# A change to a kernel

A Trainium2 kernel in raw Bass. Each change is traced through the code before it is run; then its result is given, and at the end why.

## The inputs

From the reference program:

~~~python
D_MODEL = 1024
BATCH = 1
SEQ = 512
DEPTH = 1
D_MIX = D_MODEL
HEAD_DIM = 64
N_Q_HEADS = 8
N_KV_HEADS = 2
Q_PER_KV = N_Q_HEADS // N_KV_HEADS
D_ATTN = N_Q_HEADS * HEAD_DIM
D_CONV = D_MIX - D_ATTN
CONV_WIDTH = 31
WINDOW = 128
BLOCK = 128
N_BUCKETS = 32
MAX_EXACT = N_BUCKETS // 2
MAX_DISTANCE = 128
D_FF = int(math.ceil(8 * D_MODEL / 3 / 256) * 256)
EPS = 1e-6
D_Q = N_Q_HEADS * HEAD_DIM
D_KV = N_KV_HEADS * HEAD_DIM
D_IN = D_Q + 2 * D_KV + 2 * D_CONV
A_GROUPS = 4
A_GROUP_DIM = 128
A_WIDTH = A_GROUPS * A_GROUP_DIM
CHUNK = 128
N_HEADS = 4
HEAD_DIM_2 = 128
B_WIDTH = N_HEADS * HEAD_DIM_2
KV_LATENT = 256
ROT_DIM = HEAD_DIM_2 // 4
IDX_HEADS = 4
IDX_DIM = 64
IDX_ROT = IDX_DIM // 4
TOPK_MAX = 256
Q_BLOCK = 128
ROPE_THETA = 500000.0
N_BRANCHES = 2
PEER_HEADS = 8
PEER_KEY_DIM = 256
PEER_HALF = PEER_KEY_DIM // 2
N_KEYS = 128
N_EXPERTS = N_KEYS * N_KEYS
PEER_TOPK = 16
PEER_BLOCK = 128
IN_WIDTH = sum(SPLITS)
_drawn_inputs = setup_inputs
def setup_inputs(seed=0):
    out = dict(first_inputs(seed))
    for name, value in second_inputs(seed + 1).items():
        if name != "x":
            out[name + "_2"] = value
    return out
def setup_inputs(seed=0):
    import zlib
    import numpy as np
    out = dict(_drawn_inputs(seed))
    spreads = {}
    factors = {'conv_ln_b': 3.159,
     'attn_sinks': 7.174,
     'norm1_g_2': 5.615,
     'v_norm_g_2': 25.198,
     'v_norm_b_2': 24.584,
     'spatial_b_2': 2.785,
     'kv_norm_g_2': 8.0,
     'q_norm_g_2': 8.0,
     'k_norm_g_2': 8.0,
     'norm2_g_2': 56.396}
    for name, (base, spread) in spreads.items():
        noise = np.random.default_rng([zlib.crc32(name.encode()), seed]).standard_normal(out[name].shape)
        drawn = base * np.exp(spread * noise) if base else spread * noise
        out[name] = __import__('jax').numpy.asarray(drawn.astype(out[name].dtype))
    for name, factor in factors.items():
        out[name] = (out[name] * factor).astype(out[name].dtype)
    return out
~~~

## The kernel

This version passes the check below. Parts that the changes do not touch are left out, as marked.

~~~python
import math
from contextlib import ExitStack
import numpy as np
import concourse.bass as bass
from concourse import mybir
F32 = mybir.dt.float32
F32R = mybir.dt.float32r
I32 = mybir.dt.int32
U32 = mybir.dt.uint32
ALU = mybir.AluOpType
ACT = mybir.ActivationFunctionType
AX_X = mybir.AxisListType.X
# ... lines 13 to 74 left out
    after = min(slot, GATE_UPS) + max(min(slot, ups) - GATE_UPS, 0) * 8 // 5
# ... lines 76 to 93 left out
def block_pair_kernel(nc, A, onehot_rows, inv_freq, out):
    ctx = ExitStack()
    with ctx:
# ... lines 97 to 117 left out
        unit_at = {}
        def unit(key, k, n, parts):
            unit_at[key] = len(units)
# ... lines 121 to 125 left out
        for c in range(CC):
            for name, first in (("cg", QT + 2 + CC), ("ca", QT + 2)):
# ... lines 128 to 136 left out
        for c in range(2):
            unit(("pw", c), CC, 2 * P, [(0, A["w_conv_pw"][c])])
# ... lines 139 to 148 left out
        for n, name in ((2, "ci"), (1, "qn"), (0, "vn")):
            for j in range(4):
                unit((name, j), 2, 512, [(0, A["w_in_2_vqc"][n][:, 2 * j:2 * j + 2, :])])
            if name == "ci":
                unit(("kw", 0), KD, 68, [(0, A["w_in_2_kw"][0])])
                for c in range(4):
                    unit(("u2", c), KD, P, [(0, A["w_in_2_u"][c])])
        for c in range(16):
            unit(("gt", c), KD, P, [(0, A["w_in_2_gates"][c])])
        for c in range(4):
            unit(("wa", c), 4, 2 * P, [(0, A["w_a_out_2"][c])])
            unit(("wb", c), 4, 2 * P, [(0, A["w_b_out_2"][c])])
# ... lines 161 to 329 left out
        LOW_BY_DVE = unit_at[("u", FIRST_GATE_UP)]
        BESIDE_TAPS = range(unit_at[("cg", 2)], unit_at[("q", 3)] + 1)
# ... lines 332 to 343 left out
        def _(pe):
# ... lines 345 to 352 left out
            def full(last, *key):
                last.then_inc(s(f"full{number[key] % 8}"), 1)
            def split(out, wh, wl, xh, xl, first, last, begins=False):
# ... lines 356 to 359 left out
                return pe.matmul(out, wl, xh, start=False, stop=last)
            def unit_views(key):
                u = unit_at[key]
# ... lines 363 to 365 left out
            def project(key, out, k0=0, col=0, cols=P, first=True, last=True, x0=0, ready=None, tokens=T):
                wh, wl = unit_views(key)
                n = units[unit_at[key]][0]
                for k in range(n):
                    if ready:
                        pe.wait_ge(s(ready[0]), ready[1] + k + 1)
                    mm = split(out, wh[:, k, col:col + cols], wl[:, k, col:col + cols], XH[:, x0 + k, 0:tokens],
                               XL[:, x0 + k, 0:tokens],
                               first and k == 0, last and k == n - 1, begins=k == 0 and col == 0)
# ... lines 375 to 419 left out
            def rows_part(name, h, i, outs, xh, xl, last, tokens=range(NT), begins=True, ready=None, made=None):
                wh, wl = unit_views((name, h, i))
                for t in tokens:
                    tok = slice(t * P, (t + 1) * P)
                    for j in range(2):
# ... lines 425 to 427 left out
                        mm = split(outs[t][:, :], xh[:, k, tok], xl[:, k, tok], wh[:, j, :], wl[:, j, :], k == 0,
                                   k == 2 * last + 1, begins=begins and j == 0 and t == tokens[0])
                    if i == last:
                        full(mm, *made, h, t)
            def rows_tail(name, outs, xh, xl, last, made):
                for t in range(NT):
                    rows_part(name, 1, last - 1, outs, xh, xl, last, (t,), t == 0)
                    rows_part(name, 1, last, outs, xh, xl, last, (t,), t == NT - 1, made=made)
            def rows_of(name, made, xh, xl, last, first=0, outs=None, ready=None):
                outs = outs or [take(*made, 0, t) for t in range(NT)]
                for i in range(first, last + 1):
                    rows_part(name, 0, i, outs, xh, xl, last, ready=ready, made=made)
                outs = [take(*made, 1, t) for t in range(NT)]
                for i in range(last - 1):
                    rows_part(name, 1, i, outs, xh, xl, last)
                rows_tail(name, outs, xh, xl, last, made)
# ... lines 444 to 451 left out
            def first_projections():
                by_halves(0, [(key, key) for key in (("cg", 0), ("ca", 0), ("cg", 1))])
                bias_rows()
                tile(("ca", 1), ("ca", 1))
                for c in range(2, CC):
                    tile(("cg", c), ("cg", c))
                    tile(("ca", c), ("ca", c))
# ... lines 459 to 503 left out
            def last_chunk_taps(g):
                w0, w1 = TAP_GROUPS[g]
                out = take("cv", g)
                for w in range(w0, w1):
                    pe.wait_ge(s("diags_made"), w + 1)
                    if w == 0:
                        wait_read(pe, ("ca", CC - 1))
# ... lines 511 to 521 left out
            def conv_tail(mix):
# ... lines 523 to 539 left out
                for c in range(2):
                    for j in range(2):
                        out = take("pw", 2 * c + j)
                        mm = project(("pw", c), out[:, :], col=j * P, x0=4,
                                     ready=("conv_lo", 0) if c == j == 0 else None)
                        full(mm, "pw", 2 * c + j)
            def mix_out(mix):
                for c in range(CC):
                    wait_read(pe, ("pw", c))
# ... lines 549 to 556 left out
            def natural(name, between):
                def part(j, tokens, begins=True):
                    wh, wl = unit_views((name, j))
                    for t in tokens:
                        tok = slice(t * P, (t + 1) * P)
                        if name == "ci" and t % 2 == 0:
# ... lines 563 to 569 left out
                if name == "ci":
# ... lines 571 to 587 left out
            def u2(c):
                tile(("u2", c), ("u2", c))
            def index_keys():
                out = take("kw", 0)
                full(project(("kw", 0), out[0:68, :], cols=68), "kw", 0)
                u2(0)
# ... lines 594 to 634 left out
            def second_projections():
                natural("ci", {})
                index_keys()
                u2(1)
                u2(2)
                index_transposes()
                latent()
                u2(3)
# ... lines 643 to 712 left out
            def merge_and_out():
                for u in range(KD // 2):
                    for j, name in enumerate(("wa", "wb")):
# ... lines 716 to 765 left out
            def down():
                outs = {}
                for x in range(NEXP):
                    u = unit_at[("e", x)]
# ... lines 770 to 806 left out
        def _(sp):
# ... lines 808 to 824 left out
            for u in range(1, 6):
                stream(u)
            for h in range(NH):
                wait_read(sp, ("brow", h))
            sp.dma_start(skew_dram, brow[:, :, :]).then_inc(s("skew_out"), 16)
            sp.wait_ge(s("skew_out"), 16)
            back = bass.AP(skew_dram.tensor, P - 1, [[NH * SKEW - 1, P], [SKEW, NH], [1, 2 * P]])
            sp.dma_start(biasT[:, :, :], back).then_inc(s("bias_landed"), 16)
            def second_inputs():
                wait_full(sp, ("rows", 1, 1, NT - 1))
                sp.dma_start(posi[:, :], A["positions_2"].rearrange("a (t p) -> p (a t)", p=P),
                             allow_slow_non_contiguous=True).then_inc(s("pos_landed"), 16)
                sp.dma_start(invb[:, :], inv_freq.partition_broadcast(P)).then_inc(s("pos_landed"), 16)
                for j, w in enumerate(("w_uk_2", "w_uv_2")):
                    sp.dma_start(wukv[:, :, j * P:(j + 1) * P], chunked(A[w][0])).then_inc(s("wukv_landed"), 16)
                sp.dma_start(gkv[:, :], A["kv_norm_g_2"].partition_broadcast(P)).then_inc(s("gains_landed"), 16)
                sp.dma_start(gqk[:, 0, :], A["q_norm_g_2"].partition_broadcast(P)).then_inc(s("gains_landed"), 16)
                sp.dma_start(gqk[:, 1, :], A["k_norm_g_2"].partition_broadcast(P)).then_inc(s("gains_landed"), 16)
                sp.dma_start(gvb[:, 0, :], A["v_norm_g_2"].partition_broadcast(P)).then_inc(s("gains_landed"), 16)
                sp.dma_start(gvb[:, 1, :], A["v_norm_b_2"].partition_broadcast(P)).then_inc(s("gains_landed"), 16)
                sp.dma_start(bsb[:, :, :], A["spatial_b_2"].partition_broadcast(P)).then_inc(s("gains_landed"), 16)
                sp.dma_start(wsr[:, :, :], A["spatial_w_2"][0].rearrange("g t s -> t g s")).then_inc(s("wsr_landed"), 16)
            def store_activation(x):
                wait_read(sp, ("a", x))
                sp.dma_start(ad[x], ac[:, x % NAC, :]).then_inc(s(f"a_out{x % NAC}"), 16)
            def load_weighing(x):
                if x >= NAG:
                    sp.wait_ge(s("ga"), x - NAG + 1)
                if x < SENT:
                    sp.wait_ge(s(f"a_out{x % NAC}"), 16 * (x // NAC + 1))
                    sp.dma_start(ar[:, x % NAG, :], ad[x]).then_inc(s(f"ag_landed{x % NAG}"), 16)
                sp.dma_start(gr[:, x % NAG, :], gd[x]).then_inc(
                    s(f"ag_landed{x % NAG}"), 16)
            for u in range(6, unit_at[("u", 0)]):
                stream(u)
                if u == unit_at[("ci", 0)] + 2:
                    second_inputs()
                if u == unit_at[("wo", 0, 2)]:
                    wait_full(sp, ("cv", NT - 1))
                    sp.dma_start(gain_row, A["mix_post_row"].partition_broadcast(P)).then_inc(s("post_row_landed"), 16)
                if u == unit_at[("wg", 3)]:
                    for h in range(2):
                        for tile in range(NT):
                            wait_read(sp, ("rows", 0, h, tile))
                    sp.dma_start(gain_row, A["ffn_post_row"].partition_broadcast(P)).then_inc(s("post_row_landed"), 16)
            for c in range(KD):
                wait_read(sp, ("wa", c))
                wait_read(sp, ("wb", c))
            sp.wait_ge(s("merged"), KD)
            sp.dma_start(skn[:, :, :], A["peer_subkeys_2"][0].rearrange("h a n d -> n (h a) d")).then_inc(
                s("subkeys_landed"), 16)
            for u in range(unit_at[("u", 0)], unit_at[("u", NEXP - 1)] + 1):
                stream(u)
                if u == unit_at[("wq", 4)]:
                    wait_read(sp, ("xt", 3, 1, KD // 2 - 1))
                    sp.dma_start(gain_row, A["norm2_row"].partition_broadcast(P)).then_inc(s("gain_row_landed"), 16)
                for x in range(NEXP):
                    if unit_at[("u", x)] == u:
                        if NAC <= x < SENT + NAC:
                            store_activation(x - NAC)
                        if x == LOAD_AT:
                            for tt in range(NGT):
                                sp.wait_ge(s(f"g_out{tt}"), 16)
                            for early in range(NAG - 1):
                                load_weighing(early)
            for x in range(NEXP):
                stream(unit_at[("e", x)])
                if x + NAG - 1 < NEXP:
                    load_weighing(x + NAG - 1)
            store(sp)
        @block.gpsimd
        def _(pool):
            pool.memset(ones[:, :], 1.0).then_inc(s("ones_made"), 1)
            pool.memset(eps[:, :], EPS).then_inc(s("ones_made"), 1)
            pool.memset(ident[:, :], 0.0).then_inc(s("ident_made"), 1)
            pool.wait_ge(s("ident_made"), 1)
            pool.affine_select(out=ident[:, :], in_=ident[:, :], compare_op=ALU.not_equal, fill=1.0, base=0,
                               pattern=[[-1, P]], channel_multiplier=1).then_inc(s("ident_made"), 1)
            pool.iota(iota128[:, :], pattern=[[1, P]], base=0, channel_multiplier=0,
                      allow_small_or_imprecise_dtypes=True).then_inc(s("iota_made"), 1)
# ... lines 905 to 911 stand in the diff
                    pool.memset(causal[:, :], 0.0).then_inc(s("causal_made"), 1)
                    pool.wait_ge(s("causal_made"), 1)
                    pool.affine_select(out=causal[:, :], in_=causal[:, :], compare_op=ALU.is_ge, fill=NEG, base=0,
                                       pattern=[[-1, P]], channel_multiplier=1).then_inc(s("causal_made"), 1)
                pool.wait_ge(s("w_hi"), u + 1)
                if u >= NW:
                    pool.wait_ge(s("w_begun"), u - NW + 2)
                m = k * n
                pool.tensor_tensor(WL[:, u % NW, 0:m], wraw[:, u % NR, 0:m], WH[:, u % NW, 0:m].bitcast(F32),
                                   ALU.subtract).then_inc(s("w_lo"), 1)
            pool.wait_ge(s("index_made"), 1)
            for row in range(2 * HS):
                if row >= NGATHER:
                    pool.wait_ge(s("rows_used"), row - NGATHER + 1)
                pool.indirect_dma_start(out=gathered[:, row % NGATHER, :], out_offset=None,
                                        in_=(u_rows if row < HS else v_rows)[:, :],
                                        in_offset=bass.IndirectOffsetOnAxis(ap=gidx[:, row % HS:row % HS + 1], axis=0)
                                        ).then_inc(s(f"row_landed{row % NGATHER}"), 16)
        @block.scalar
# ... lines 931 to 937 stand in the diff
                    k, n, parts = units[u]
                    arrived[u % NR] += 16 * len(parts)
                    act.wait_ge(s(f"w_landed{u % NR}"), arrived[u % NR])
                    if u >= NW:
                        act.wait_ge(s("w_begun"), u - NW + 2)
                    act.activation(WH[:, u % NW, 0:k * n], wraw[:, u % NR, 0:k * n], ACT.Copy).then_inc(s("w_hi"), 1)
                    cast[0] += 1
            def root_mean(m, n=D):
                ss = wait_full(act, ("ss", m))
                act.activation(rt[:, :], ss[:, :], ACT.Sqrt, bias=eps[:, 0:1], scale=1.0 / n).then_inc(frees(("ss", m)), 1)
            def square(k, src):
                if k >= RING:
                    act.wait_ge(s("squares_used"), k - RING + 1)
                act.activation(sq[:, k % RING, :], src, ACT.Square).then_inc(s("squares"), 1)
            def row_square(j, h, t):
                src = wait_full(act, ("rows", j, h, t))
                if 4 * h + t >= 2:
                    act.wait_ge(s("rows_squared"), 8 * j + 4 * h + t - 1)
                act.activation(junk[:, t % 2 * 512:t % 2 * 512 + 512], src[:, :], ACT.Square,
                               accum_out=(half_sum, row_sum)[h][:, t:t + 1]).then_inc(s("rows_squared"), 1)
            def row_root(j, t):
                act.wait_ge(s("rows_squared"), 8 * j + 4 + t + 1)
                act.wait_ge(s("half_means"), j + 1)
                act.activation(y_root[:, t:t + 1], row_sum[:, t:t + 1], ACT.Sqrt, bias=half_mean[:, t:t + 1],
                               scale=1.0 / D).then_inc(s("y_roots"), 1)
            def norm_root(n, t):
                if n == 3:
                    for h in range(2):
                        wait_read(act, ("rows", 2, h, t))
                elif n:
                    act.wait_ge(s("rows_added"), (n - 1) * NT + t + 1)
                else:
                    act.wait_ge(s(f"x_landed{t}"), 16)
                act.activation(junk, hN[:, t, :], ACT.Square, accum_out=h_sum[:, t:t + 1]).then_inc(s("norm_squared"), 1)
                act.wait_ge(s("norm_squared"), n * NT + t + 1)
                act.activation(h_root[:, t:t + 1], h_sum[:, t:t + 1], ACT.Sqrt, bias=eps[:, 0:1],
                               scale=1.0 / D).then_inc(s("norm_roots"), 1)
            def high_half(n, half, gain, chunks=range(KD)):
                tok = half_of_tokens(half)
                for c in chunks:
                    src = wait_full(act, ("xt", n, half, c // 2))
                    at = c % 2 * HALF
                    act.activation(XH[:, c, tok], src[:, at:at + HALF], ACT.Copy, scale=vcol(gain, c)).then_inc(
                        s("x_hi"), 1)
            def prepare():
                act.wait_ge(s("ones_made"), 2)
                norm_root(0, 0)
                act.wait_ge(s("columns_landed"), 32)
# ... lines 986 to 996 stand in the diff
                    act.activation(brow[:, h, :], src[:, 0:SKEW], ACT.Copy).then_inc(frees(("brow", h)), 1)
            def first_projections():
                for c in range(CC):
                    cast_to(("cg", c))
                    src = wait_full(act, ("cg", c))
# ... lines 1002 to 1010 stand in the diff
                    cast_to(("v", 0) if key == ("vT", 0) else ("q", 1) if key == ("v", 0) else key)
                    src = wait_full(act, key)
                    act.activation(dst, src[:, :], ACT.Copy).then_inc(frees(key), 1)
                    last_chunk_diags()
            diags, stages = [0], iter(diags_plan)
            def last_chunk_diags():
                for w in range(diags[0], diags[0] + next(stages, 0)):
                    if w >= len(tap_diag):
                        g = next(n for n, (w0, w1) in enumerate(TAP_GROUPS) if w0 <= w - len(tap_diag) < w1)
                        wait_full(act, ("cv", g))
                    at = w * CC + CC - 1
                    act.activation(tap_diag[w % len(tap_diag)], ident[:, :], ACT.Copy,
                                   scale=taps[:, at:at + 1]).then_inc(s("diags_made"), 1)
                    diags[0] = w + 1
            def attention():
                for b in range(NT):
                    w = P if b == 0 else 2 * P
                    st = st1[:, b % 2]
                    act.wait_ge(s("sink_gap"), b + 1)
                    for h in range(NH):
                        act.activation(sc1[:, b % 2, h, 0:w], sc1[:, b % 2, h, 0:w], ACT.Exp, bias=st[:, 1, h:h + 1],
                                       accum_out=st[:, 2, h:h + 1])
                    act.activation(st[:, 4, :], st[:, 3, :], ACT.Exp).then_inc(s("exps"), 1)
                    last_chunk_diags()
                    for i in range(NH // 2):
                        src = wait_full(act, ("pT", b, i))
                        kt0 = 1 if b == 0 else 0
                        if b and i == 0:
                            wait_full(act, ("o", b - 1))
                        act.activation(pT1[:, 2 * i:2 * i + 2, kt0:2, :],
                                       src[:, :].rearrange("p (h t q) -> p h t q", h=2, t=2)[:, :, kt0:2, :],
                                       ACT.Copy).then_inc(frees(("pT", b, i)), 1)
                    src = wait_full(act, ("o", b))
                    act.activation(XH[:, 0:4, b * P:(b + 1) * P], src[:, :].rearrange("p (c q) -> p c q", c=4),
                                   ACT.Copy).then_inc(s("att_hi"), 1)
            def conv_tail():
                cast_to(("wo", 0, 1), 0)
                for c in range(CC):
                    act.wait_ge(s("centred"), c + 1)
                    square(c, cacc[:, c, :])
                root_mean(1, CC * P)
                cast_to(("pw", 0), 0)
                for c in range(CC):
                    act.wait_ge(s("ln_scaled"), c + 1)
                    act.activation(cacc[:, c, :], cacc[:, c, :], ACT.Silu, bias=vcol("ln_b", c)).then_inc(s("conv_silu"), 1)
                cast_to(("pw", 1), 0)
# ... lines 1057 to 1063 stand in the diff
                    act.activation(XH[:, 4 + c, :], src[:, :], ACT.Copy).then_inc(s("pw_hi"), 1)
# ... lines 1065 to 1074 stand in the diff
                        row_root(j, t)
                    if t:
                        norm_root(n, t - 1)
                cast_to((name, 1, last), 2)
                high_half(n, 0, gain, range(KD // 2))
                norm_root(n, NT - 1)
                high_half(n, 0, gain, range(KD // 2, KD))
                cast_to((name, 1, last), 3)
                high_half(n, 1, gain)
            sil = y[:, 0:2, :]
            ff = y[:, 2:4, :]
            def feed_forward():
                def high(c):
                    wait_read(act, ("fu", c))
                    act.activation(fH[:, c, :], ff[:, c % 2, :], ACT.Copy).then_inc(s("f_hi"), 1)
                for c in range(KF):
                    cast_to(("wg", c))
                    src = wait_full(act, ("fg", c))
                    if c >= 2:
                        wait_read(act, ("fu", c - 2))
                    act.activation(sil[:, c % 2, :], src[:, :], ACT.Silu).then_inc(frees(("fg", c)), 1)
                    cast_to(("wu", c))
                    if c >= 1:
                        high(c - 1)
                high(KF - 1)
            def act_link(ins):
                act_links[0] += 1
                ins.then_inc(s("act_link"), 1)
                act.wait_ge(s("act_link"), act_links[0])
            act_links = [0]
            def root(dst, src, n, signal):
                act.activation(dst, src, ACT.Sqrt, bias=eps[:, 0:1], scale=1.0 / n).then_inc(s(signal), 1)
            def second_projections():
                for f in range(2):
                    act.wait_ge(s("angles"), f + 1)
                    act.activation(cosin[:, f, :, :].rearrange("p t n -> p (t n)"), rt_angle(f), ACT.Sin).then_inc(
                        s("trig"), 1)
                cast_to(("ci", 3))
                for t in range(NT):
                    src = wait_full(act, ("ci", t))
                    act.activation(vga[:, t, 0:256], src[:, 0:256], ACT.Square, accum_out=css[:, t:t + 1])
                    act.activation(qi[:, t, 0:4, :], src[:, 256:512].rearrange("p (h d) -> p h d", h=4), ACT.Copy)
                    act.activation(ck[:, t, :], src[:, 0:256], ACT.Copy).then_inc(frees(("ci", t)), 1)
                wait_read(act, ("ci", NT - 1))
                root(crs, css, 256, "c_root")
                cast_to(("kw", 0))
                src = wait_full(act, ("kw", 0))
                act.activation(kwT[:, :], src[0:68, :], ACT.Copy).then_inc(frees(("kw", 0)), 1)
                def u2(c):
                    cast_to(("u2", c))
                    src = wait_full(act, ("u2", c))
                    act.activation(ug[:, c, :], src[:, :], ACT.Gelu_apprx_tanh).then_inc(frees(("u2", c)), 1)
                def index_relu(b):
                    n = (b + 1) * P
                    for h in range(4):
                        src = wait_full(act, ("ix", b, h))
                        if b > 1 or h >= 2:
                            act.wait_ge(s("index_added"), 4 * (b - 1) + h - 1)
                        act.activation(rl[:, h % 2, 0:n], src[:, 0:n], ACT.Relu, scale=HD ** -0.5).then_inc(
                            frees(("ix", b, h)), 1)
                u2(0)
                src = wait_full(act, ("kwn", 0))
                kw = src[:, 0:NT * 68].rearrange("p (t n) -> p t n", t=NT)
                act.activation(qi[:, :, 4, :], kw[:, :, 0:64], ACT.Copy)
                act.activation(widx[:, :, :], kw[:, :, 64:68], ACT.Copy, scale=0.5).then_inc(frees(("kwn", 0)), 1)
                u2(1)
                u2(2)
                for h in range(3):
                    src = wait_full(act, ("iT", h))
                    act.activation(qiT[:, h, :], src[:, :], ACT.Copy).then_inc(frees(("iT", h)), 1)
                for j in range(2):
                    src = wait_full(act, ("cT", j))
                    act.activation(cnT[:, j, :], src[:, :], ACT.Copy).then_inc(frees(("cT", j)), 1)
                u2(3)
                index_relu(1)
                for i in range(2):
                    src = wait_full(act, ("kv", i))
                    kv = src[:, :].rearrange("p (t j n) -> p t j n", t=2, j=2)
                    act.activation(qk[:, 2 * i:2 * i + 2, 4, :], kv[:, :, 0, :], ACT.Copy)
                    act.activation(vv[:, 2 * i:2 * i + 2, :], kv[:, :, 1, :], ACT.Copy).then_inc(frees(("kv", i)), 1)
                index_relu(2)
                cast_to(("qn", 1))
                index_relu(3)
                cast_to(("qn", 3))
                for t in range(NT):
                    src = wait_full(act, ("qn", t))
                    act.activation(qk[:, t, 0:4, :], src[:, :].rearrange("p (h d) -> p h d", h=4), ACT.Copy).then_inc(
                        frees(("qn", t)), 1)
                src = wait_full(act, ("wT", 0))
                act.activation(wT[:, :, :], src[:, :].rearrange("p (g n) -> p g n", g=GR), ACT.Copy).then_inc(
                    frees(("wT", 0)), 1)
                cast_to(("vn", 1))
                act.wait_ge(s("k_squares"), 1)
                root(krs, kss, P, "k_root")
                cast_to(("vn", 3))
                act.wait_ge(s("rotated"), 1)
                for t in range(NT):
                    src = wait_full(act, ("vn", t))
                    act.activation(vga[:, t, :], src[:, :], ACT.Gelu_apprx_tanh, accum_out=vsum[:, t:t + 1]).then_inc(
                        frees(("vn", t)), 1)
                act.wait_ge(s("v_mean"), 1)
                act.wait_ge(s("index_added"), 12)
                for t in range(NT):
                    act_link(act.activation(rl[:, t % 2, :], vga[:, t, :], ACT.Square, bias=nmean[:, t:t + 1],
                                            accum_out=vss[:, t:t + 1]))
                root(vrs, vss, T, "v_root")
            def sparse_attention():
                for h in range(5):
                    src = wait_full(act, ("hT", h))
                    act.activation(qkT[:, h, :], src[:, :], ACT.Copy).then_inc(frees(("hT", h)), 1)
                def gates(first, end):
                    for c in range(first, end):
                        cast_to(("gt", c))
                        src = wait_full(act, ("gt", c))
                        if c >= 8:
                            act.wait_ge(s("gated_u"), NT)
                        act.activation(gt[:, c, :], src[:, :], ACT.Sigmoid).then_inc(frees(("gt", c)), 1)
                def exps(b):
                    act.wait_ge(s("amax"), b + 1)
                    for h in range(4):
                        last = act.activation(att[b][:, h, :], att[b][:, h, :], ACT.Exp, bias=amax[b % 2][:, h:h + 1],
                                              accum_out=ansum[b % 2][:, h:h + 1])
                    last.then_inc(s("exps2"), 1)
                def values(b):
                    for kt in range(b + 1):
                        src = wait_full(act, ("pT2", b, kt))
                        if kt == 0 and b:
                            wait_full(act, ("yb", b - 1))
                        act.activation(pT2[:, kt, :, :].rearrange("p h q -> p (h q)"), src[:, :], ACT.Copy).then_inc(
                            frees(("pT2", b, kt)), 1)
                    src = wait_full(act, ("yb", b))
                    act.activation(qkT[:, 0:4, b * P:(b + 1) * P], src[:, :].rearrange("p (h q) -> p h q", h=4),
                                   ACT.Copy).then_inc(frees(("yb", b)), 1)
                gates(0, 5)
                exps(0)
                exps(1)
                gates(5, 6)
                values(0)
                gates(6, 7)
                values(1)
                gates(7, 11)
                exps(2)
                gates(11, 12)
                values(2)
                gates(12, 13)
                exps(3)
                gates(13, 16)
                values(3)
            def merge_and_out():
                wait_full(act, ("gt", 2 * KD - 1))
                act.wait_ge(s("gated_u"), NT)
                for c in range(4):
                    act.activation(XH[:, c, :], ug[:, c, :], ACT.Copy).then_inc(s("branch_hi"), 1)
# ... lines 1228 to 1234 stand in the diff
                    act.activation(XH[:, c, :], y[:, c, :], ACT.Copy).then_inc(s("merged_hi"), 1)
            def ranked_by(hp):
                return hp // 2 * 3 + hp % 2 + 1
            def choose_experts():
                def sub(hp):
                    src = wait_full(act, ("sub", hp))
                    if hp >= 4:
                        act.wait_ge(s("ranked"), ranked_by(hp - 4))
                    act.activation(subs[:, hp % 4, :, :].rearrange("p a b -> p (a b)"), src[:, :], ACT.Copy).then_inc(
                        frees(("sub", hp)), 1)
                for hp in range(2 * PH):
                    cast_to(("wq", hp), 2)
                    for p in (0, 1) if hp == 0 else () if hp == 1 else (hp,):
                        src = wait_full(act, ("q2", p))
                        if p >= 2:
                            wait_full(act, ("sub", p - 2))
                        act.activation(qq[:, p % 2, :], src[:, :], ACT.Copy).then_inc(frees(("q2", p)), 1)
                    if hp:
                        sub(hp - 1)
                    for x in range(hp * UP_BY_PART, (hp + 1) * UP_BY_PART):
                        activate(x)
                    if hp == 0:
                        for q in range(4):
                            src = wait_full(act, ("sk", q))
                            act.activation(skT[:, 4 * q:4 * q + 4, :].rearrange("p a b -> p (a b)"), src[:, :],
                                           ACT.Copy).then_inc(frees(("sk", q)), 1)
                sub(2 * PH - 1)
            def activate(x):
                cast_to(("u", x), 2)
                src = wait_full(act, ("a", x))
                if NAC <= x < SENT:
                    act.wait_ge(s(f"a_out{x % NAC}"), 16 * (x // NAC))
                act.activation(ac[:, x % NAC, :] if x < SENT else kept[:, x - SENT, :], src[:, 0:TD], ACT.Gelu_apprx_tanh).then_inc(
                    frees(("a", x)), 1)
            def up_and_gates():
                for x in range(2 * PH * UP_BY_PART, NEXP):
                    if x == FIRST_GATE_UP - UP_AFTER_SEL:
                        for t in range(NTD):
                            src = wait_full(act, ("sel", t))
                            tok = slice(t * P, (t + 1) * P)
                            act.activation(ijcol[:, 0, tok], src[:, 0:P], ACT.Copy)
                            act.activation(ijcol[:, 1, tok], src[:, P:2 * P], ACT.Copy)
                            act.activation(gcol[:, tok], src[:, 2 * P:3 * P], ACT.Copy).then_inc(frees(("sel", t)), 1)
                    activate(x)
                    if x == EXPS_AFTER:
                        act.wait_ge(s("best_less_max"), 1)
                        flat = best[:, :, :, :].rearrange("p a b c -> p (a b c)")
                        act.activation(flat, flat, ACT.Exp).then_inc(s("gate_exps"), 1)
                    for four in fours_of(x):
                        copy_gates(four)
                    activate_rows(x - FIRST_GATE_UP)
                    if x >= NEXP - 2:
                        high_weighed(x - (NEXP - 2))
            def copy_gates(four):
                per = GTOK // TOK4
                tt, at = four // per, four % per * TOK4
                if at == 0 and tt >= 2:
                    act.wait_ge(s(f"g_out{tt - 2}"), 16)
                src = wait_full(act, ("gm", four))
                act.activation(Gs[:, tt % 2, :, at:at + TOK4].rearrange("p i t -> p t i"),
                               src[:, :].rearrange("p (t i) -> p t i", t=TOK4), ACT.Copy).then_inc(frees(("gm", four)), 1)
                if at + TOK4 == GTOK:
                    for n in range(tt * per, (tt + 1) * per):
                        wait_read(act, ("gm", n))
                    act.dma_start(gd.rearrange("i j t -> j i t")[:, :, tt * GTOK:(tt + 1) * GTOK], Gs[:, tt % 2, :, :]).then_inc(s(f"g_out{tt}"), 16)
            def activate_rows(slot):
                for n, (first, end) in enumerate(((0, UP_ROWS_1), (UP_ROWS_1, UP_ROWS_2))):
                    if slot == slot_after_row(end - 1) + 2:
                        act.wait_ge(s("rows_used"), end)
                        act.activation(gdot[:, first:end], gdot[:, first:end], ACT.Gelu_apprx_tanh).then_inc(
                            s("rows_active"), 1)
            def high_weighed(x):
                act.wait_ge(s("ga"), x + 1)
                if x >= NGA:
                    act.wait_ge(s("down_done"), x - NGA + 1)
                act.activation(GH[:, x % NGA, :], ga[:, x % 2, :], ACT.Copy).then_inc(s("ga_hi"), 1)
            def down():
                for x in range(NEXP):
                    cast_to(("e", x), 2)
                    if x + 2 < NEXP:
# ... lines 1315 to 1331 left out
        def _(dve):
# ... lines 1333 to 1413 left out
            def convolution():
                def gated(c):
                    wait_read(dve, ("cg", c))
                    src = wait_full(dve, ("ca", c))
                    dve.tensor_tensor(hpad[:, c, TAPS - 1:], src[:, :], sg[:, c % 2, :], ALU.mult).then_inc(
                        frees(("ca", c)), 1)
                before, tapped, beside = {}, [0], iter(BESIDE_TAPS)
                def tap(c, w):
# ... lines 1422 to 1424 left out
                    if w == 0:
                        gated(c)
                        wait_read(dve, ("ca", c))
# ... lines 1428 to 1507 left out
            def conv_tail():
# ... lines 1509 to 1521 left out
                for c in range(CC):
                    dve.wait_ge(s("pw_hi"), c + 1)
                    src = wait_full(dve, ("pw", c))
                    dve.tensor_tensor(XL[:, 4 + c, :], src[:, :], XH[:, 4 + c, :].bitcast(F32), ALU.subtract).then_inc(
                        frees(("pw", c)), 1)
# ... lines 1527 to 1560 left out
            def rotate(x, half, at, heads, signal=None):
# ... lines 1562 to 1570 left out
                last = dve.tensor_tensor(x2, tmp[2], tmp[3], ALU.add)
                last.then_inc(signal, 1) if signal else link(last)
# ... lines 1573 to 1584 left out
            def index_sums(b):
                n = (b + 1) * P
                sc = isc[b]
                for h in range(4):
# ... lines 1589 to 1592 left out
                    else:
                        dve.wait_ge(s("index_added"), 4 * (b - 1) + h)
                        add = dve.scalar_tensor_tensor(out=sc, in0=rl[:, h % 2, 0:n], scalar=w, in1=sc,
# ... lines 1596 to 1606 left out
            def head_norms():
# ... lines 1608 to 1611 left out
                for t in range(NT):
# ... lines 1613 to 1615 left out
                    last = dve.tensor_reduce(kss[:, 5 * t:5 * t + 5], sqs, AX_X, ALU.add)
                last.then_inc(s("k_squares"), 1)
# ... lines 1618 to 1688 left out
            def merge_and_out():
# ... lines 1690 to 1694 left out
                for c in range(KD):
# ... lines 1696 to 1699 left out
                    src = wait_full(dve, ("wb", c))
                    dve.tensor_tensor(gt[:, KD + c, :], src[:, :], gt[:, KD + c, :], ALU.mult).then_inc(
                        frees(("wb", c)), 1)
                    wait_read(dve, ("wa", c))
                    wait_read(dve, ("wb", c))
# ... lines 1705 to 1709 left out
            def best16(src, work, values, indices, made, ranked):
# ... lines 1711 to 1725 left out
                for t in range(NT):
                    dve.wait_ge(s("dve_link"), second[t])
                    last = dve.max_index(indices(t, 1), values(t, 1), work(t))
                last.then_inc(s("ranked"), 1)
# ... lines 1730 to 1873 left out
            def gate_matrices():
# ... lines 1875 to 1893 left out
                for x in range(FIRST_GATE_UP, NEXP):
# ... lines 1895 to 1900 left out
                    low(unit_at[("u", x)] + 2)
# ... lines 1902 to 1912 left out
            def down():
                for x in range(NEXP):
# ... lines 1915 to 1919 left out
                    low(unit_at[("e", x)] + 2)
# ... lines 1921 to 1989 left out
~~~

## The check

Each version is built for the chip and then run in the instruction-level simulator with its race detector on. The run must end, and the outputs must be finite and agree with the reference within bounds. A version can fail by a data race, a semaphore race, a deadlock, NaN or inf, wrong values, a read of memory that it has not written, or a refusal by the build. The simulator fills memory that was never written with NaN and refuses most reads of bytes that still belong to an earlier tile.

## Change 1, to the kernel above

~~~diff
--- before.py
+++ after.py
@@ -905,7 +905,7 @@
             for u, (k, n, _) in enumerate(units[:LOW_BY_DVE]):
                 if u in BESIDE_TAPS:
                     continue
-                if u == unit_at[("ci", 0)]:
+                if u == unit_at[("u2", 1)]:
                     pool.wait_ge(s("wsr_landed"), 16)
                     pool.affine_select(out=wsr[:, :, :], in_=wsr[:, :, :], compare_op=ALU.is_ge, fill=0.0, base=0,
                                        pattern=[[0, GR], [-1, P]], channel_multiplier=1).then_inc(s("spatial_masked"), 1)
@@ -931,7 +931,7 @@
         def _(act):
             cast = [0]
             arrived = [0] * NR
-            def cast_to(key_or_u, ahead=1):
+            def cast_to(key_or_u, ahead=2):
                 u1 = key_or_u if type(key_or_u) is int else unit_at[key_or_u] + ahead
                 while cast[0] <= min(u1, len(units) - 1):
                     u = cast[0]
@@ -986,11 +986,11 @@
                 norm_root(0, 1)
                 cast_to(0)
                 high_half(0, 0, "mix_pre")
+                cast_to(1)
                 norm_root(0, 2)
                 norm_root(0, 3)
-                cast_to(1)
+                cast_to(2)
                 high_half(0, 1, "mix_pre")
-                cast_to(2)
             def bias_rows():
                 for h in range(NH):
                     src = wait_full(act, ("brow", h))
@@ -1002,9 +1002,9 @@
                     if c >= 2:
                         wait_read(act, ("ca", c - 2))
                     act.activation(sg[:, c % 2, :], src[:, :], ACT.Sigmoid).then_inc(frees(("cg", c)), 1)
-                    cast_to(("ca", c))
                     if c == 1:
                         bias_rows()
+                    cast_to(("ca", c))
                 for key, dst in [(("kk", 0), kk[:, :]), (("vT", 0), vT[:, :]), (("q", 0), q1[:, 0, :]),
                                  (("v", 0), v1[:, :, :].rearrange("p t n -> p (t n)"))] + [
                                      (("q", c), q1[:, c, :]) for c in range(1, 4)]:
@@ -1057,7 +1057,7 @@
                 for c in range(CC):
                     act.wait_ge(s("conv_silu"), c + 1)
                     act.activation(XH[:, 4 + c, :], cacc[:, c, :], ACT.Copy).then_inc(s("conv_hi"), 1)
-                cast_to(("pw", 1))
+                cast_to(("pw", 1), 1)
                 wait_full(act, ("pw", CC - 1))
                 for c in range(CC):
                     src = wait_full(act, ("pw", c))
@@ -1065,10 +1065,10 @@
             def rows_and_norm(name, j, last, gain):
                 n = j + 1
                 if j < 2:
-                    cast_to((name, 0, last))
+                    cast_to((name, 0, last), 1)
                     for t in range(NT):
                         row_square(j, 0, t)
-                cast_to((name, 1, last))
+                cast_to((name, 1, last), 1)
                 for t in range(NT):
                     if j < 2:
                         row_square(j, 1, t)
@@ -1228,7 +1228,7 @@
                 wait_read(act, ("yb", NT - 1))
                 for c in range(4):
                     act.activation(XH[:, 4 + c, :], qkT[:, c, :], ACT.Copy).then_inc(s("branch_hi"), 1)
-                cast_to(("wb", 3))
+                cast_to(("wb", 3), 1)
                 wait_full(act, ("wb", KD - 1))
                 for c in range(KD):
                     act.wait_ge(s("merged"), c + 1)
~~~

### Trace

1. The hunks, in order.
   - Pool: the block that waits `wsr_landed`, masks `wsr` and makes `causal` moves from unit `("ci", 0)` to `("u2", 1)`.
   - ACT: `cast_to` default `ahead` goes from 1 to 2 (`WH[u % NW]`, `wraw[u % NR]`, `w_hi`, `w_begun`).
   - `prepare`: `cast_to(1)` and `cast_to(2)` each move earlier.
   - `first_projections`: `bias_rows()` goes ahead of `cast_to(("ca", c))`.
   - `conv_tail`, `rows_and_norm` (two calls) and `merge_and_out` get an explicit 1, so they keep their old distance.

2. Pool block. At `("u2", 1)` Pool waits `wsr_landed` 16. SP issues that load in `second_inputs()`, after streaming `("ci", 0)+2` and after `wait_full(sp, ("rows", 1, 1, NT - 1))`. Neither needs a Pool product of a unit after `u2`. Could a consumer need the mask or `causal` before PE reaches `u2`1, so that Pool never arrives? ACT reads `wT` only after `qn`, and unit order is ci, kw, u2 0..3, qn. The first printed index result taken by ACT is `index_relu(1)`, after `u2(3)`. Both lie later than `u2`1. The PE and DVE waits themselves are left out. `spatial_masked` and `causal_made` are still incremented after their writes, so a waiting consumer stays ordered.

3. Overwrite by an earlier cast. For every u >= `NW`, the cast first does `act.wait_ge(s("w_begun"), u - NW + 2)`: unit u-NW+1 must have begun. The guard depends on u, not on `ahead`. The Trainium skill says matmuls complete in program order, so a signal from a matmul of the next unit covers the matmuls issued before it. `rows_tail` delays the last unit's begin to `t == NT - 1`, after unit last-1 is used for all tokens. `wraw` is guarded by `w_landed`. No new race shows here; the signals inside `by_halves` are left out.

4. Does `ahead=2` make a wait that ACT itself must satisfy? For key index k the deepest cast is k+2 and waits `w_begun >= k + 4 - NW`. `NW` is not printed. With `NW` = 3 that is k+1, so unit k has begun; a larger `NW` asks less. At `("cg", c)`, `("kw", 0)`, `u2(c)` and `("gt", c)`, the next line is `wait_full` of the same key, and at `("wg", c)` it is `wait_full` of `("fg", c)`, a stronger demand. For `gt` 0, 5 and 15 the cast ends at `gt` 2, `gt` 7 and `wb` 0, and each waits only for its own key's begin. These close. The existing `cast_to(("u", x), 2)` before `wait_full(act, ("a", x))` has the same form and distance.

5. Start, numbering cg0, ca0, cg1, ca1, cg2, ca2 as 0..5. `prepare` casts 0, 1, 2 with no wait if `NW` is 3. `cast_to(("ca", 0))` reaches 3 and waits 2; `cast_to(("cg", 1))` reaches 4 and waits 3. PE runs cg0, ca0, cg1 by halves, and `high_half(0, 1)` is already issued. Then PE runs `bias_rows()` before ca1. Casting 5 waits 4, ca1's begin, which follows those bias tiles. ACT now drains `brow` first, so even a full set of banks cannot tie the two. SP has streamed units 1..5 before waiting for `brow` reads, and ACT needs at most 4 before `bias_rows()`. Closed.

6. `cast_to(("ca", c))`: the next full wait is cg c+1, which PE issues after ca c. For the middle trip c=2 the cast reaches 7 and waits 6. The last trip is followed by kk. `("wu", c)` is alike: fg c+1 follows, and on the last trip `high` feeds only `down` rows. Closed.

7. Keys whose cast target differs from the next wait. `("v", 0)` casts from `("q", 1)`, so at `NW` = 3 it waits for q1's begin before ACT copies v and makes later diagonals. Could PE put `last_chunk_taps` ahead of q1 and need those diagonals? Lines 459 to 503 and `diags_plan` are left out. `("qn", 1)` stands before `index_relu(3)`, and `("vn", 1)` before `k_root`; whether PE places dependent work before those begins is unseen too. No printed line closes a cycle.

8. SP order. After `("wo", 0, 2)` it waits for cv; q3's deeper cast reaches only two units past q3, and `conv_tail` still asks for `("wo", 0, 1)` at 0. After `("ci", 0)+2` it waits for the last rows, while `cast_to(("ci", 3))` comes after those rows were consumed. At `("wg", 3)` it waits for reads of rows 0, which precede the feed-forward. Closed.

9. No fault follows from the printed lines. The riskiest new access is the earlier cast into `WH[u % NW]`, ordered by `act.wait_ge(s("w_begun"), u - NW + 2)`. What remains is a deadlock at the mismatched keys of step 7. The forecast is a pass.

Verdict before the run: it passes the check (chance of passing: 80 in 100).

### Result

The version passed the check.

## Why change 1 passed

A near version deadlocked:

~~~text
DeadlockException: Deadlock detected!
simulate(): machine quiescent with 14 timeline(s) still parked — deadlock:
  Core 0: ACT waits for PE, PE waits for ACT.
  Core 0: ACT is stuck at I-15072 (Activation, kernel.py:943): w_begun (Sem109) is 3 and must be >= 4. PE I-286 (Matmult, kernel.py:356) would add 1, but comes 1 instruction after I-285, where PE is stuck; 407 more instructions would add to it.
  Core 0: PE is stuck at I-285 (EventSemaphore, just before kernel.py:356): free3 (Sem112) is 1 and must be >= 2. ACT I-
~~~

From that version to this one:

~~~diff
--- before.py
+++ after.py
@@ -1003,7 +1003,7 @@
                         wait_read(act, ("ca", c - 2))
                     act.activation(sg[:, c % 2, :], src[:, :], ACT.Sigmoid).then_inc(frees(("cg", c)), 1)
-                    cast_to(("ca", c))
                     if c == 1:
                         bias_rows()
+                    cast_to(("ca", c))
                 for key, dst in [(("kk", 0), kk[:, :]), (("vT", 0), vT[:, :]), (("q", 0), q1[:, 0, :]),
                                  (("v", 0), v1[:, :, :].rearrange("p t n -> p (t n)"))] + [
~~~

The tight place is the second conv chunk. PE runs `by_halves` over cg0, ca0 and cg1, then `bias_rows()`, then `tile(("ca", 1), ("ca", 1))`. With `ahead=2`, `cast_to(("ca", 1))` casts unit 5, and its wait `act.wait_ge(s("w_begun"), u - NW + 2)` asks for 4 begun units when `NW` is 3, which fits the message. The fourth unit to begin is ca1, which PE issues after its bias tiles.

In the near version ACT made that cast before `bias_rows()`. The message shows ACT held with `w_begun` at 3, needing 4, and PE I-286 about to add the missing 1. PE stood one instruction earlier, at I-285, on `free3`, which was 1 and had to be 2. The message says that PE waits for ACT, and the only drains the differing lines move are the `frees(("brow", h))` copies, so the bank is likely a `brow` bank.

In this version `bias_rows()` comes first. Those copies free the banks, PE begins ca1, and the later cast finds its count. The rule comes from the code and the message: ACT must not wait for a unit's begin while PE needs a bank drain that ACT issues after that wait.

On a chip. No chip run of this version is shown, and a pass in the simulator leaves that open.

The trace in hindsight. The forecast was right. Step 5 decided it: it found that casting unit 5 waits for 4, ca1's begin, and that ACT now drains `brow` first. The near version's message shows the same demand of 4 begun units, with 3 reached. `NW` = 3 was a guess in steps 4 to 7; the message agrees with it. Step 9 named the cast into `WH` as the riskiest access, although the near failure lay at the place of step 5. Step 3 left the signals inside `by_halves` open, and steps 2 and 7 left PE and DVE orders open because those lines are left out. The pass settles these doubts for the simulator's run only.

To carry over. When a prefetch on an engine is made deeper, work out which unit's begin its new wait needs, and check that every bank drain the other engine needs before that begin is issued ahead of the wait.
